# A change to a kernel

A Trainium2 kernel in Tile for eight cores. Each change is traced through the code before it is run; then its result is given, and at the end why.

## The inputs

From the reference program:

~~~python
D_MODEL = 1024
BATCH = 1
SEQ = 256
DEPTH = 4
GRID_W = 64
CTX_LEN = 256
N_MIXERS = 3
N_HEADS = 16
HEAD_DIM = D_MODEL // N_HEADS
WIN_H = 8
WIN_W = 16
CONV_W = 3
POOL_WINDOWS = (2, 4, 8, 16)
N_POOL_GROUPS = len(POOL_WINDOWS)
POOL_GC = D_MODEL // N_POOL_GROUPS
D_FF = ((8 * D_MODEL // 3 + 255) // 256) * 256
N_MOD = 6
EPS = 1e-6
N_LAYERS_A = (DEPTH + 2) // 3
N_LAYERS_B = (DEPTH + 1) // 3
N_LAYERS_C = DEPTH // 3
kernel_name = "hybrid_natten_shortconv_pool_dit"
_drawn_inputs = setup_float32
def setup_float32(seed: int = 0) -> dict:
    key = jax.random.key(0)
    ks = jax.random.split(key, 20)
    D, F = D_MODEL, D_FF
    f32 = jnp.float32
    def nrm(k, shape, s):
        return jax.random.normal(k, shape, f32) * s
    return {
        "x": nrm(ks[0], (BATCH, SEQ, D), 1.0),
        "c": nrm(ks[1], (BATCH, D), 1.0),
        "ctx": nrm(ks[2], (BATCH, CTX_LEN, D), 1.0),
        "c_ctx": nrm(ks[3], (D,), 1.0),
        "adaln_w": nrm(ks[4], (DEPTH, D, N_MOD * D), 0.5 * D ** -0.5),
        "adaln_b": nrm(ks[5], (DEPTH, N_MOD * D), 0.02),
        "norm_mix_g": 1.0 + nrm(ks[6], (DEPTH, D), 0.05),
        "norm_ffn_g": 1.0 + nrm(ks[7], (DEPTH, D), 0.05),
        "ffn_w1": nrm(ks[8], (DEPTH, D, F), D ** -0.5),
        "ffn_w3": nrm(ks[9], (DEPTH, D, F), D ** -0.5),
        "ffn_w2": nrm(ks[10], (DEPTH, F, D), F ** -0.5),
        "na_w_qkv": nrm(ks[11], (N_LAYERS_A, D, 3 * D), D ** -0.5),
        "na_w_o": nrm(ks[12], (N_LAYERS_A, D, D), D ** -0.5),
        "na_rpb": nrm(ks[13], (N_LAYERS_A, N_HEADS, 2 * WIN_H - 1, 2 * WIN_W - 1), 0.2),
        "sc_w_in": nrm(ks[14], (N_LAYERS_B, D, 3 * D), D ** -0.5),
        "sc_conv_w": nrm(ks[15], (N_LAYERS_B, CONV_W, D), CONV_W ** -0.5),
        "sc_w_out": nrm(ks[16], (N_LAYERS_B, D, D), D ** -0.5),
        "pool_w": nrm(ks[17], (N_LAYERS_C, N_POOL_GROUPS, POOL_GC, POOL_GC), POOL_GC ** -0.5),
        "pool_scale": 1.0 + nrm(ks[18], (N_LAYERS_C, D), 0.1),
        "final_g": 1.0 + nrm(ks[19], (D,), 0.05),
    }
def setup_float32(seed=0):
    import zlib
    import numpy as np
    out = dict(_drawn_inputs(seed))
    spreads = {}
    factors = {'na_rpb': 8.0}
    for name, (base, spread) in spreads.items():
        noise = np.random.default_rng([zlib.crc32(name.encode()), seed]).standard_normal(out[name].shape)
        drawn = base * np.exp(spread * noise) if base else spread * noise
        out[name] = __import__('jax').numpy.asarray(drawn.astype(out[name].dtype))
    for name, factor in factors.items():
        out[name] = (out[name] * factor).astype(out[name].dtype)
    return out
def setup_inputs():
    return {k: jnp.asarray(v).astype(jnp.bfloat16) for k, v in setup_float32(0).items()}
~~~

## The kernel

This version passes the check below. Parts that the changes do not touch are left out, as marked.

~~~python
from concourse import mybir
import concourse.bass as bass
BF = mybir.dt.bfloat16
F32 = mybir.dt.float32
AL = mybir.AluOpType
AF = mybir.ActivationFunctionType
AX = mybir.AxisListType
GROUP = [list(range(8))]
S8 = ("core_a", "core_b", "hbm")
EPS = 1e-6
# ... lines 11 to 23 stand in the diff
        "c": (None, S8),
        "ctx": (None, None, S8),
        "c_ctx": (S8,),
        "adaln_w": (None, S8, None),
        "norm_mix_g": (None, S8),
# ... lines 29 to 40 left out
class K:
    def __init__(self, tc, ins, outs, pools):
        self.tc, self.nc, self.ins, self.outs = tc, tc.nc, ins, outs
        self.cst, self.wt, self.ex, self.ac, self.ps = pools
        self.n = 0
        self.pending, self.cc, self.sems, self.wq = {}, {}, {}, []
    def psum(self, shape, tag, dtype=F32):
        self.n += 1
        return self.ps.tile(shape, dtype, name=f"{tag}_{self.n}", tag=tag, bufs={"mm": 4, "big": 2, "msc": 2}[tag])
    def act(self, shape, tag, dtype=F32, bufs=None):
        self.n += 1
        kw = {} if bufs is None else {"bufs": bufs}
        return self.ac.tile(shape, dtype, name=f"{tag}_{self.n}", tag=tag, **kw)
    def raw(self, t):
        return t[:].bitcast(mybir.dt.int32)
    def chan(self, stream, outs, ring=None):
        self.pending[stream] = (list(outs), ring or len(outs))
    def exch(self, out, src, pattern, kind, stream):
        pend = self.pending.pop(stream, None)
        if pend is None:
            self.send(self.cc[stream], out, src, pattern, kind, stream)
            return
        outs, n = pend
        with self.tc.collective(replica_groups=GROUP, shared_outs=[t[:] for t in outs], sems=n, stream=stream) as cc:
            self.cc[stream] = cc
            self.sems[stream] = list(cc.sems)[-len(outs):]
            self.send(cc, out, src, pattern, kind, stream)
    def send(self, cc, out, src, pattern, kind, stream):
# ... lines 69 to 79 stand in the diff
            self.tc.add_manual_dep(i.ins, self.wq[-WINDOW].ins.name,
                                   mybir.DependencyInfo(mybir.DependencyClass.Sync, mybir.DependencyReason.DATA), reason="window")
        self.wq.append(i)
    def setup(self):
        nc, ins, cst = self.nc, self.ins, self.cst
        self.pid = nc.sync.partition_id()
        pid = self.pid
        V = cst.tile([28, 128], BF, name="vecs")
        self.adw = {}
        cT = cst.tile([128, 2], BF, name="cT")
        self.xl = {s: cst.tile([128, 2, 128], BF, name=f"xl_{s}") for s in "cx"}
        q = nc.sync
        nc.scalar.dma_start(out=cT[:, 0:1], in_=ins["c"][0:1, :].rearrange("o p -> p o"))
        q.dma_start(out=cT[:, 1:2], in_=ins["c_ctx"][:].unsqueeze(1))
        self.load_adaln(0, 0, 2)
        q.dma_start(out=self.xl["c"][:], in_=ins["ctx"][0].rearrange("(t p) f -> p t f", p=128))
        q.dma_start(out=V[0:4, :], in_=ins["norm_mix_g"][:, :])
        q.dma_start(
            out=V[4:28, :],
            in_=ins["adaln_b"][:, :].rearrange("l (j c) -> (l j) c", j=6)[:, bass.ds(pid * 128, 128)],
# ... lines 100 to 112 stand in the diff
                                pattern=[[-1, 128]], channel_multiplier=1)
        hot = cst.tile([128, 1], F32, name="hot")
        nc.vector.memset(hot[:], 0.0)
        nc.scalar.activation(hot[:], hot[:], AF.Tanh)
        idb = cst.tile([128, 128], BF, name="idb")
        nc.vector.tensor_copy(idb[:], idf[:])
        self.hotw = cst.tile([128, 512], BF, name="hotw")
        nc.vector.memset(self.hotw[:], 0.25)
        ones = cst.tile([128, 1], BF, name="ones")
        nc.vector.memset(ones[:], 1.0)
        self.idf, self.idb, self.ones = idf, idb, ones
        th = cst.tile([128, 2], F32, name="cth")
        nc.scalar.activation(th[:], cT[:], AF.Tanh, scale=0.5)
        hc = cst.tile([128, 2], F32, name="chalf")
        nc.vector.tensor_scalar(hc[:], cT[:], 0.5, None, AL.mult)
        sc = cst.tile([128, 2], BF, name="silu_c")
        nc.vector.scalar_tensor_tensor(sc[:], th[:], 1.0, hc[:], AL.add, AL.mult)
# ... lines 130 to 133 left out
        self.xT = {}
        self.VT = self.vectors(V, 28)
        self.residual_in("c")
    def residual_in(self, s):
        nc = self.nc
# ... lines 139 to 147 stand in the diff
        nc, cst = self.nc, self.cst
        vps = self.psum([128, n], "msc", BF)
        nc.tensor.transpose(vps[:], V[:, :], self.idb[0:n, 0:n])
        VT = cst.tile([128, n], F32, name=f"VT{n}")
        nc.vector.tensor_copy(VT[:], vps[:])
        return VT
    def vec2(self):
        self.VT2 = self.vectors(self.V2, 9)
        self.taps = self.cst.tile([128, 3, 128], BF, name="taps")
        for i in range(3):
            self.nc.vector.tensor_scalar(self.taps[:, i, :], self.idb[:], self.VT2[:, 5 + i:6 + i], None, AL.mult)
    def load_adaln(self, l, a, b):
        d = self.adw.setdefault(l, {})
# ... lines 161 to 165 left out
    def adaln(self, l, adw, j0, j1):
        nc, n = self.nc, (j1 - j0) * 2
        ps = self.psum([128, 8, n], "msc")
# ... lines 169 to 176 left out
    def adaln_recv(self, l, j0, j1):
        nc, rcv, M = self.nc, self.modr[(l, j0)], self.M[l]
# ... lines 179 to 181 left out
        A = self.A[l]
# ... lines 183 to 190 left out
    def load_cols(self, name, src, parts, js=(0, 1, 2)):
        t = {j: self.wt.tile([128, 8, 128], BF, name=f"{name}{j}", tag=f"w3x{j}", bufs=2) for j in js}
        for j in js:
            for h in range(parts):
                n = 8 // parts
                self.wdma(t[j][:, n * h:n * h + n, :], src[128 * n * h:128 * n * (h + 1), bass.ds(self.pid * 128 + j * 1024, 128)].rearrange("(k p) c -> p k c", p=128))
        return t
# ... lines 198 to 202 left out
    def load_ffn(self, l):
# ... lines 204 to 206 left out
        w2 = self.wt.tile([128, 3, 1024], BF, name=f"w2_{l}", tag="w2", bufs=2)
# ... lines 208 to 219 left out
        for half, dr0 in ((0, 5), (1, 4)):
# ... lines 221 to 224 left out
        for half in range(2):
# ... lines 226 to 232 left out
        for half in range(2):
# ... lines 234 to 238 left out
    def bias(self, lhs):
        for lh in lhs:
            r = self.raw_b[:, lh, :]
            win = bass.AP(tensor=r.tensor, offset=r.offset, ap=[list(r.ap[0]), [31, 6], [1, 64]])
            self.nc.vector.tensor_tensor(self.B[:, lh], win, self.mask[:].unsqueeze(1).to_broadcast([128, 6, 64]), AL.add)
    def pool_consts(self):
        nc, cst = self.nc, self.cst
        self.df = cst.tile([128, 2, T], F32, name="pm_d")
        nc.gpsimd.iota(self.df[:], pattern=[[-128, 2], [1, T]], base=0, channel_multiplier=-1, allow_small_or_imprecise_dtypes=True)
        self.ed = cst.tile([128, 2, 8], F32, name="pm_e")
        for i, (b, st) in enumerate(((0, 1), (8, -1))):
            nc.gpsimd.iota(self.ed[:, i, :], pattern=[[st, 8]], base=b, channel_multiplier=0, allow_small_or_imprecise_dtypes=True)
    def pool_scalars(self):
        nc, cst = self.nc, self.cst
        vp = nc.vector.partition_id()
        self.grp = vp // 2
        tab = cst.tile([128, 4, 4], F32, name="pm_tab")
        for w in range(4):
            h = float(1 << w)
            for i, v in enumerate((h, 1 - h, 2 * h, 0.5 / h)):
                nc.gpsimd.memset(tab[:, w, i:i + 1], v)
# ... lines 260 to 309 stand in the diff
        q = self.act([128, nt], "rs_q", bufs=4)
        nc.vector.tensor_tensor(q[:], y, y, AL.mult)
        v = self.act([128, nt], "rs_v", bufs=4)
        nc.vector.scalar_tensor_tensor(v[:], q[:], -1.0, m[:], AL.mult, AL.mult)
        p = self.act([128, nt], "rs_p", bufs=4)
        nc.vector.scalar_tensor_tensor(p[:], v[:], 4.2, v[:], AL.add, AL.mult)
        p2 = self.act([128, nt], "rs_p2", bufs=4)
        nc.vector.scalar_tensor_tensor(p2[:], p[:], 7.0, v[:], AL.add, AL.mult)
# ... lines 318 to 370 stand in the diff
        v = self.act([128, 2, 128], f"v_{s}", BF, bufs=1)
        for t in range(2):
# ... lines 373 to 396 stand in the diff
        out, prev = [], None
        def finish(p):
            P, sm = p
            r = self.act([128, 1], "rcp", bufs=4)
            nc.vector.reciprocal(r[:], sm[:])
            Pn = self.act([128, W], "Pn", BF, bufs=4)
            nc.vector.tensor_scalar(Pn[:], P[:], r[:], None, AL.mult)
            out.append(Pn)
        for S in tiles:
            if W == 512:
                S = S.rearrange("p a b -> p (a b)")
            nm = self.act([128, 1], "nmax", bufs=4)
            nc.vector.tensor_reduce(nm[:], S, axis=AX.X, op=AL.max, negate=True)
            P = self.act([128, W], "P", BF, bufs=3)
            sm = self.act([128, 1], "psumr", bufs=4)
            nc.scalar.activation(P[:], S, AF.Exp, bias=nm[:], accum_out=sm[:])
            if prev:
                finish(prev)
# ... lines 415 to 493 stand in the diff
        yield "F2"
        gb = gate_a(1, p, half(1, 1))
        gate_b(0, *ga)
        yield "F3"
        p = half(2, 0)
        yield "F4"
        q = half(2, 1)
        gate_b(1, *gb)
# ... lines 502 to 569 stand in the diff
            for k in range(2):
                nc.tensor.matmul(pz[:, t, :], lhsT=us[:, k, t * 128:(t + 1) * 128], rhs=self.W["pw"][:, k, :], start=(k == 0), stop=(k == 1))
        yield "P0"
        for t in range(2):
            nc.scalar.activation(z[:, t, :], pz[:, t, :], AF.Copy, scale=rs[:, t:t + 1])
# ... lines 575 to 659 stand in the diff
            self.nc.tensor.matmul(ps[:], lhsT=self.idb[:], rhs=self.hotw[:], start=True, stop=True)
    def ordered(self, text):
        for tok in text.split():
            st, name = tok.split(".")
# ... lines 664 to 672 left out
    def a0r(self): self.adaln_recv(0, 0, 2)
    def a0b(self): self.adaln(0, self.adw[0], 2, 6)
    def a0br(self): self.adaln_recv(0, 2, 6)
    def a1(self): self.adaln(1, self.adw[1], 0, 6)
    def a1r(self): self.adaln_recv(1, 0, 6)
    def a2(self): self.adaln(2, self.adw[2], 0, 6)
    def a2r(self): self.adaln_recv(2, 0, 6)
    def a3(self): self.adaln(3, self.adw[3], 0, 6)
    def a3r(self): self.adaln_recv(3, 0, 6)
    def b0(self): self.bias((0, 1))
    def b1(self): self.bias((2, 3))
    def load1(self):
# ... lines 685 to 687 left out
    def load1f(self):
        self.W["f1"] = self.load_ffn(1)
    def load2(self):
        self.load_adaln(2, 0, 6)
        self.W["pw"] = self.cst.tile([128, 2, 128], BF, name="pw")
        self.wdma(self.W["pw"][:], self.ins["pool_w"][0, 0].rearrange("(k p) c -> p k c", p=128))
        self.W["f2"] = self.load_ffn(2)
    def load3(self):
        self.load_adaln(3, 0, 6)
        self.W["qkv3"] = self.load_cols("wqkv1", self.ins["na_w_qkv"][1], 4, (1, 2, 0))
        self.W["o3"] = self.load_o("wo1", self.ins["na_w_o"][1])
        self.W["f3"] = self.load_ffn(3)
    def run(self):
        nc, cst, ins = self.nc, self.cst, self.ins
        self.dst, self.W, self.kv, self.Go, self.Z = {}, {}, {}, {}, {}
        self.M = [cst.tile([128, 6, 2], F32, name=f"M{l}") for l in range(4)]
# ... lines 704 to 710 stand in the diff
        self.W["o0"] = self.load_o("wo0", ins["na_w_o"][0])
# ... lines 712 to 729 stand in the diff
            tc.sbuf_pool(name="ex", bufs=1) as ex, tc.sbuf_pool(name="ac", bufs=2) as ac, \
            tc.psum_pool(name="ps", bufs=1) as ps:
        E = mybir.EngineType
        with tc.manual_schedule(engines={E.PE, E.Activation, E.DVE}):
            K(tc, ins, outs, (cst, wt, ex, ac, ps)).run()
~~~

## The check

Each version is built for the chip and then run in the instruction-level simulator with its race detector on. The run must end, and the outputs must be finite and agree with the reference within bounds. A version can fail by a data race, a semaphore race, a deadlock, NaN or inf, wrong values, a read of memory that it has not written, or a refusal by the build. The simulator fills memory that was never written with NaN and refuses most reads of bytes that still belong to an earlier tile. Tile gives a tile its slot at its first write; tiles of one tag take their slots in the order in which the code first writes them, while other ready work may be reordered; a deadlock over slots is found when the kernel is built.

## Change 1, to the kernel above

~~~diff
--- before.py
+++ after.py
@@ -11,13 +11,13 @@
 RS2 = (16 / 5) ** 2
 T = 256
 WINDOW = 4
-NT = {"x": 256, "c": 256, "x0": 128, "x1": 128}
-def width(n):
-    return n + 2 + n // 64
-def tag_of(s):
-    return {"x0": "x", "x1": "c"}.get(s, s)
+NB = {"x": 2, "c": 2, "x0": 1, "x1": 1}
+def home(s, t):
+    return (s, t) if len(s) == 1 else ("x", int(s[1]))
 def si_of(s):
     return 0 if s[0] == "x" else 1
+def shifts(t):
+    return 2 if t == 0 else 0
 def input_shard_spec():
     return {
         "x": (None, None, S8),
@@ -69,11 +69,12 @@
         r = self.sems[stream].pop(0)
         inc = cc.remote_dma_broadcast_einops(self.raw(out), self.raw(src), remote_sem=r, **{kind: pattern})
         cc.wait_inc(r, inc, acquire=[out[:]])
-    def gbuf(self, kind, s):
+    def gbuf(self, kind, s, t):
         self.n += 1
-        w = NT[s] if kind in ("Go", "Z") else width(NT[s])
+        w = 128 if kind in ("Go", "Z") else 130 + shifts(t)
+        hs, ht = home(s, t)
         tag = "G2" if kind == "Gf" else kind
-        return self.ex.tile([128, 8, w], BF, name=f"{kind}{s}_{self.n}", tag=f"{tag}_{tag_of(s)}", bufs=2 if kind[0] == "G" and kind != "Go" else 1)
+        return self.ex.tile([128, 8, w], BF, name=f"{kind}{s}_{self.n}", tag=f"{tag}{ht}_{hs}", bufs=2 if tag in ("Gm", "G2") else 1)
     def wdma(self, out, in_):
         i = self.nc.sync.dma_start(out=out, in_=in_)
         if len(self.wq) >= WINDOW:
@@ -100,13 +101,13 @@
         )
         self.W["qkv0"] = self.load_cols("wqkv0", ins["na_w_qkv"][0], 2, (1,))
         q.dma_start(out=self.xl["x"][:], in_=ins["x"][0].rearrange("(t p) f -> p t f", p=128))
-        self.W["qkv0"].update(self.load_cols("wqkv0", ins["na_w_qkv"][0], 2, (0, 2)))
         V2 = cst.tile([9, 128], BF, name="vecs2")
         q.dma_start(out=V2[0:4, :], in_=ins["norm_ffn_g"][:, :])
         q.dma_start(out=V2[4:5, :], in_=ins["final_g"][:].unsqueeze(0))
         q.dma_start(out=V2[5:8, :], in_=ins["sc_conv_w"][0])
         q.dma_start(out=V2[8:9, :], in_=ins["pool_scale"][0:1, :])
         self.V2 = V2
+        self.W["qkv0"].update(self.load_cols("wqkv0", ins["na_w_qkv"][0], 2, (0, 2)))
         idf = cst.tile([128, 128], F32, name="idf")
         nc.gpsimd.memset(idf[:], 0.0)
         nc.gpsimd.affine_select(out=idf[:], in_=idf[:], compare_op=AL.not_equal, fill=1.0, base=0,
@@ -139,9 +140,10 @@
         pt = self.psum([128, 2, 128], "msc", BF)
         for t in range(2):
             nc.tensor.transpose(pt[:, t, :], self.xl[s][:, t, :], self.idb[:])
-        xt = self.act([128, T], f"xT_{s}", bufs=3)
-        nc.vector.tensor_copy(xt[:], pt[:].rearrange("p a b -> p (a b)"))
-        self.xT[s] = xt[:]
+        for t in range(2):
+            xt = self.act([128, 128], f"xT{t}_{s}", bufs=3)
+            nc.vector.tensor_copy(xt[:], pt[:, t, :])
+            self.xT[s, t] = xt[:]
     def xin(self):
         self.residual_in("x")
     def vectors(self, V, n):
@@ -260,50 +262,58 @@
         self.tab = tab
     def pool_matrix(self):
         nc, cst = self.nc, self.cst
-        h = cst.tile([128, 4], F32, name="pm_h")
+        self.pm_h = h = cst.tile([128, 4], F32, name="pm_h")
         nc.vector.tensor_copy(h[:].unsqueeze(1), self.tab[:, bass.ds(self.grp, 1), :])
         self.PM = cst.tile([128, 2, T], BF, name="PM")
         cnt = cst.tile([128, 2, 8], F32, name="pm_c")
-        inv = cst.tile([128, T], F32, name="pm_i")
+        self.pm_i = inv = cst.tile([128, T], F32, name="pm_i")
         nc.vector.tensor_scalar(cnt[:], self.ed[:], h[:, 0:1], h[:, 2:3], AL.add, AL.min)
         nc.vector.tensor_copy(inv[:, 8:T - 8], h[:, 3:4].to_broadcast([128, T - 16]))
         nc.vector.reciprocal(inv[:, 0:8], cnt[:, 0, :])
         nc.vector.reciprocal(inv[:, T - 8:T], cnt[:, 1, :])
-        for t in range(2):
-            a = self.act([128, T], "t1", bufs=2)
-            b = self.act([128, T], "t3", bufs=2)
-            nc.vector.scalar_tensor_tensor(a[:], self.df[:, t, :], h[:, 0:1], inv[:], AL.is_le, AL.mult)
-            nc.vector.scalar_tensor_tensor(b[:], self.df[:, t, :], h[:, 1:2], a[:], AL.is_ge, AL.mult)
-            d, e = t * 128, (1 - t) * 128
-            nc.vector.tensor_tensor(self.PM[:, t, d:d + 128], b[:, d:d + 128], self.idf[:], AL.subtract)
-            nc.vector.tensor_copy(self.PM[:, t, e:e + 128], b[:, e:e + 128])
+    def pool_rows(self, t):
+        nc, h, inv = self.nc, self.pm_h, self.pm_i
+        a = self.act([128, T], "pm_a", bufs=1)
+        b = self.act([128, T], "pm_b", bufs=1)
+        nc.vector.scalar_tensor_tensor(a[:], self.df[:, t, :], h[:, 0:1], inv[:], AL.is_le, AL.mult)
+        nc.vector.scalar_tensor_tensor(b[:], self.df[:, t, :], h[:, 1:2], a[:], AL.is_ge, AL.mult)
+        d, e = t * 128, (1 - t) * 128
+        nc.vector.tensor_tensor(self.PM[:, t, d:d + 128], b[:, d:d + 128], self.idf[:], AL.subtract)
+        nc.vector.tensor_copy(self.PM[:, t, e:e + 128], b[:, e:e + 128])
+    def pm1(self): self.pool_rows(0)
+    def pm2(self): self.pool_rows(1)
     def norm_prep(self, l, half, s):
-        n = NT[s]
-        P = self.ex.tile([128, width(n)], BF, name=f"P{l}{half}{s}", tag=f"P_{tag_of(s)}", bufs=2)
-        self.nc.vector.tensor_copy(P[:, n:n + 2], self.M[l][:, 3 * half, :])
-        return P
-    def norm_a(self, s, P, scale):
-        nc, xT, n = self.nc, self.xT[s], NT[s]
-        sq = self.act([128, n], "xsq", BF, bufs=2)
+        out = []
+        for t in range(NB[s]):
+            hs, ht = home(s, t)
+            P = self.ex.tile([128, 130 + shifts(t)], BF, name=f"P{l}{half}{s}{t}", tag=f"P{ht}_{hs}", bufs=2)
+            if shifts(t):
+                self.nc.vector.tensor_copy(P[:, 128:130], self.M[l][:, 3 * half, :])
+            out.append(P)
+        return out
+    def norm_a(self, s, t, P, scale):
+        nc, xT = self.nc, self.xT[s, t]
+        sq = self.act([128, 128], "xsq", BF, bufs=4)
         nc.scalar.activation(sq[:], xT, AF.Square)
         if scale is not None:
-            nc.vector.tensor_scalar(P[:, 0:n], xT, scale, None, AL.mult)
+            nc.vector.tensor_scalar(P[:, 0:128], xT, scale, None, AL.mult)
         return sq
-    def norm_send(self, s, P, sq):
-        nc, n = self.nc, NT[s]
-        nt = n // 128
-        pss = self.psum([128, nt], "msc")
-        for t in range(nt):
-            nc.tensor.matmul(pss[:, t:t + 1], lhsT=sq[:, t * 128:(t + 1) * 128], rhs=self.ones[:], start=True, stop=True)
-        nc.vector.tensor_scalar(P[:, n + 2:n + 2 + 2 * nt].bitcast(F32), pss[:], RS2 / 1024, RS2 * EPS / 8, AL.mult, AL.add)
-        G = self.dst[s].pop(0)
+    def norm_send(self, kind, s, t, P, sq):
+        nc = self.nc
+        pss = self.psum([128, 1], "msc")
+        nc.tensor.matmul(pss[:], lhsT=sq[:], rhs=self.ones[:], start=True, stop=True)
+        c = 128 + shifts(t)
+        nc.vector.tensor_scalar(P[:, c:c + 2].bitcast(F32), pss[:], RS2 / 1024, RS2 * EPS / 8, AL.mult, AL.add)
+        G = self.dst[s, kind].pop(0)
         self.exch(G, P, "R p f -> S p R f", "repeat", s)
         return G
-    def rs_col(self, G, s):
-        nc, I32, n = self.nc, mybir.dt.int32, NT[s]
-        nt = n // 128
+    def rs_col(self, G):
+        nc, I32 = self.nc, mybir.dt.int32
+        nt = len(G)
         m = self.act([128, nt], "rs_m", bufs=4)
-        nc.vector.tensor_reduce(m[:], G[:, :, n + 2:n + 2 + 2 * nt].bitcast(F32).rearrange("p r t -> p t r"), axis=AX.X, op=AL.add)
+        for t, g in enumerate(G):
+            c = 128 + shifts(t)
+            nc.vector.tensor_reduce(m[:, t:t + 1], g[:, :, c:c + 2].bitcast(F32).rearrange("p r t -> p t r"), axis=AX.X, op=AL.add)
         yi = self.act([128, nt], "rs_y", I32, bufs=4)
         nc.vector.tensor_scalar(yi[:], m[:].bitcast(I32), -0.5, float(0x5F3759DF), AL.mult, AL.add)
         y = yi[:].bitcast(F32)
@@ -318,53 +328,56 @@
         rs = self.act([128, nt], "rs", bufs=6)
         nc.vector.scalar_tensor_tensor(rs[:], p2[:], 7.0, y, AL.add, AL.mult)
         return rs
-    def rs_row(self, rs, s):
-        nc, n = self.nc, NT[s]
-        rp = self.psum([128, n], "msc")
-        for t in range(n // 128):
-            nc.tensor.matmul(rp[:, t * 128:(t + 1) * 128], lhsT=rs[:, t:t + 1].to_broadcast([128, 128]), rhs=self.idf[:],
-                             start=True, stop=True)
-        R = self.act([128, n], "R", bufs=4)
+    def rs_row(self, rs):
+        nc, nt = self.nc, rs.shape[1]
+        rp = self.psum([128, nt, 128], "msc")
+        for t in range(nt):
+            nc.tensor.matmul(rp[:, t, :], lhsT=rs[:, t:t + 1].to_broadcast([128, 128]), rhs=self.idf[:], start=True, stop=True)
+        R = self.act([128, nt, 128], "R", bufs=4)
         nc.scalar.copy(R[:], rp[:])
         return R
-    def proj(self, G, w_of, s, M=128):
-        nc, n = self.nc, NT[s] + 2
-        ps = self.psum([128, n], "mm")
-        for k in range(8):
-            nc.tensor.matmul(ps[0:M, :], lhsT=w_of(k), rhs=G[:, k, 0:n], start=(k == 0), stop=(k == 7))
+    def proj(self, G, w_of, M=128):
+        nc = self.nc
+        ps = self.psum([128, len(G), 130], "mm")
+        for t, g in enumerate(G):
+            n = 128 + shifts(t)
+            for k in range(8):
+                nc.tensor.matmul(ps[0:M, t, 0:n], lhsT=w_of(k), rhs=g[:, k, 0:n], start=(k == 0), stop=(k == 7))
         return ps
+    def tok(self, ps, M=128):
+        return ps[0:M, :, 0:128]
     def shift(self, ps, s, M=128, scale=None):
-        c = NT[s] + si_of(s)
+        c = 128 + si_of(s)
         b = self.act([128, 1], "b", bufs=12)
         if scale is None:
-            self.nc.scalar.copy(b[0:M, :], ps[0:M, c:c + 1])
+            self.nc.scalar.copy(b[0:M, :], ps[0:M, 0, c:c + 1])
         else:
-            self.nc.scalar.activation(b[0:M, :], ps[0:M, c:c + 1], AF.Copy, scale=scale)
+            self.nc.scalar.activation(b[0:M, :], ps[0:M, 0, c:c + 1], AF.Copy, scale=scale)
         return b
     def qk(self, ps, R, s, nm):
         nc = self.nc
         f = 0.125 if nm == "q" else 1.0
-        t = self.act([128, T], "qk_t", bufs=3)
-        nc.vector.tensor_tensor(t[:], ps[:, 0:T], R[:], AL.mult)
+        t = self.act([128, 2, 128], "qk_t", bufs=3)
+        nc.vector.tensor_tensor(t[:], self.tok(ps), R[:], AL.mult)
         b = self.shift(ps, s, scale=f)
         o = self.act([128, T], f"{nm}_{s}", BF, bufs=1)
-        nc.scalar.activation(o[:], t[:], AF.Identity, bias=b[:], scale=f)
+        nc.scalar.activation(o[:], t[:].rearrange("p a b -> p (a b)"), AF.Identity, bias=b[:], scale=f)
         return o
     def qkv(self, l, s, G, d):
-        nc, c, w = self.nc, T + si_of(s), self.W[f"qkv{l}"]
-        ps = {"k": self.proj(G, lambda k: w[1][:, k, :], s)}
-        rs = self.rs_col(G, s)
+        nc, c, w = self.nc, 128 + si_of(s), self.W[f"qkv{l}"]
+        ps = {"k": self.proj(G, lambda k: w[1][:, k, :])}
+        rs = self.rs_col(G)
         yield "Q0"
         if "q" in d:
-            ps["q"] = self.proj(G, lambda k: w[0][:, k, :], s)
-        R = self.rs_row(rs, s)
+            ps["q"] = self.proj(G, lambda k: w[0][:, k, :])
+        R = self.rs_row(rs)
         for nm in ps:
             d[nm] = self.qk(ps[nm], R, s, nm)
         yield "Q1"
         pv = self.psum([128, 3, 128], "mm")
         for t in (2, 0, 1):
             for k in range(8):
-                lhs = G[:, k, t * 128:(t + 1) * 128] if t < 2 else G[:, k, c:c + 1].to_broadcast([128, 128])
+                lhs = G[t][:, k, 0:128] if t < 2 else G[0][:, k, c:c + 1].to_broadcast([128, 128])
                 nc.tensor.matmul(pv[:, t, :], lhsT=lhs, rhs=w[2][:, k, :], start=(k == 0), stop=(k == 7))
         vb = self.act([128, 128], "vb", bufs=2)
         nc.scalar.copy(vb[:], pv[:, 2, :])
@@ -373,24 +386,26 @@
             nc.vector.scalar_tensor_tensor(v[:, t, :], pv[:, t, :], rs[:, t:t + 1], vb[:], AL.mult, AL.add)
         d["v"] = v
         yield "Q2"
-    def scores(self, q, kvs, lbias, ts):
+    def scores(self, q, kvs, lbias):
         nc = self.nc
         nb = len(kvs)
-        out = []
-        for h in range(2):
-            hs = slice(h * 64, (h + 1) * 64)
-            S = None
-            for i, t in enumerate(ts):
-                if S is None or nb == 2:
-                    S = self.psum([128, 2, T], "mm")
+        out = {}
+        tiles = {}
+        for t in range(2):
+            for h in range(2):
+                hs = slice(h * 64, (h + 1) * 64)
+                key = (h, t) if nb == 2 else t
+                if key not in tiles:
+                    tiles[key] = self.psum([128, 2, T], "mm")
+                S = tiles[key]
                 for j, kv in enumerate(kvs):
                     b = lbias is not None and j == 0
-                    slot = S[:, j if nb == 2 else i, :]
+                    slot = S[:, j if nb == 2 else h, :]
                     nc.tensor.matmul(slot, lhsT=q[hs, t * 128:(t + 1) * 128], rhs=kv["k"][hs, :], start=True, stop=not b)
                     if b:
                         d0 = 2 - 2 * t
                         nc.tensor.matmul(slot, lhsT=self.flip[:], rhs=self.B[:, lbias * 2 + h, d0:d0 + 4, :].rearrange("p a b -> p (a b)"), start=False, stop=True)
-                out.append(S[:] if nb == 2 else S[:, i, :])
+                out[h, t] = S[:] if nb == 2 else S[:, h, :]
         return out
     def softmax(self, tiles, W):
         nc = self.nc
@@ -415,79 +430,83 @@
             prev = (P, sm)
         finish(prev)
         return out
-    def attend(self, s, l, kvs, lbias, ts, engines):
-        nc = self.nc
-        nk, n = 2 * len(kvs), len(ts) * 128
-        S = self.scores(kvs[0]["q"], kvs, lbias, ts)
+    def attend(self, s, l, kvs, lbias):
+        nc = self.nc
+        nk = 2 * len(kvs)
+        S = self.scores(kvs[0]["q"], kvs, lbias)
         yield "A0"
-        m = len(ts)
-        Pn = self.softmax(S[:m], nk * 128)
-        yield "A1"
-        Pn += self.softmax(S[m:], nk * 128)
-        yield "A2"
-        PT = [self.act([128, nk, n], f"PT{h}", BF, bufs=2) for h in range(2)]
-        for h in range(2):
-            for i in range(m):
+        Pn = []
+        for t in range(2):
+            Pn.append(self.softmax([S[0, t], S[1, t]], nk * 128))
+            yield f"A{t + 1}"
+        self.Go[s] = []
+        for t in range(2):
+            PT = []
+            for h in range(2):
                 tp = self.psum([128, nk, 128], "big", BF)
                 for k in range(nk):
-                    nc.tensor.transpose(tp[:, k, :], Pn[m * h + i][:, k * 128:(k + 1) * 128], self.idb[:])
-                cp = nc.scalar.copy if engines[i] == "a" else nc.vector.tensor_copy
-                cp(PT[h][:, :, i * 128:(i + 1) * 128], tp[:])
-            yield f"A{h + 3}"
-        po = self.psum([128, n], "msc")
-        for h in range(2):
-            hs = slice(h * 64, (h + 1) * 64)
-            for k in range(nk):
-                nc.tensor.matmul(po[hs, :], lhsT=kvs[k // 2]["v"][:, k % 2, hs], rhs=PT[h][:, k, :], start=(k == 0), stop=(k == nk - 1))
-        o = self.ex.tile([128, n], BF, name=f"o{l}_{s}", tag=f"o_{tag_of(s)}", bufs=2)
-        nc.vector.tensor_copy(o[:], po[:])
-        self.o_send(o, s)
-        yield "A5"
-    def o_send(self, o, s):
-        self.Go[s] = self.dst[s].pop(0)
-        self.exch(self.Go[s], o, "R p f -> S p R f", "repeat", s)
-    def out_proj(self, w, gate, s):
-        ps = self.psum([128, NT[s]], "msc")
+                    nc.tensor.transpose(tp[:, k, :], Pn[t][h][:, k * 128:(k + 1) * 128], self.idb[:])
+                PT.append(self.act([128, nk, 128], f"PT{h}", BF, bufs=2))
+                (nc.scalar.copy if t == 0 or h == 0 else nc.vector.tensor_copy)(PT[h][:], tp[:])
+            yield f"A{2 * t + 3}"
+            po = self.psum([128, 128], "msc")
+            for h in range(2):
+                hs = slice(h * 64, (h + 1) * 64)
+                for k in range(nk):
+                    nc.tensor.matmul(po[hs, :], lhsT=kvs[k // 2]["v"][:, k % 2, hs], rhs=PT[h][:, k, :], start=(k == 0), stop=(k == nk - 1))
+            o = self.ex.tile([128, 128], BF, name=f"o{l}_{s}{t}", tag=f"o{t}_{s}", bufs=2)
+            nc.vector.tensor_copy(o[:], po[:])
+            self.o_send(o, s, t)
+            yield f"A{2 * t + 4}"
+    def o_send(self, o, s, t):
+        G = self.dst[s, f"Go{t}"].pop(0)
+        self.Go[s].append(G)
+        self.exch(G, o, "R p f -> S p R f", "repeat", s)
+    def out_proj(self, w, gate, s, t):
+        ps = self.psum([128, 128], "msc")
         for k in range(8):
-            self.nc.tensor.matmul(ps[:], lhsT=w[:, k, :], rhs=self.Go[s][:, k, :], start=(k == 0), stop=(k == 7))
-        self.residual(ps, gate, s)
-    def residual(self, ps, gate, s):
-        xn = self.act([128, NT[s]], f"xT_{tag_of(s)}", bufs=3)
-        self.nc.vector.scalar_tensor_tensor(xn[:], ps[:], gate, self.xT[s], AL.mult, AL.add)
-        self.xT[s] = xn[:]
+            self.nc.tensor.matmul(ps[:], lhsT=w[:, k, :], rhs=self.Go[s][t][:, k, :], start=(k == 0), stop=(k == 7))
+        self.residual(ps[:], gate, s, t)
+    def residual(self, ps, gate, s, t):
+        hs, ht = home(s, t)
+        xn = self.act([128, 128], f"xT{ht}_{hs}", bufs=3)
+        self.nc.vector.scalar_tensor_tensor(xn[:], ps, gate, self.xT[s, t], AL.mult, AL.add)
+        self.xT[s, t] = xn[:]
     def ffn(self, l, s, G):
-        nc, n = self.nc, NT[s]
+        nc, nb = self.nc, NB[s]
         w1, w3, w2 = self.W[f"f{l}"]
-        a = [self.act([128, n], f"a{i}_{tag_of(s)}", BF, bufs=1) for i in range(3)]
         rows = (128, 128, 96)
+        own = s if nb == 2 else "xc"[int(s[1])]
+        a = [self.act([128, nb, 128], f"a{i}_{own}", BF, bufs=1) for i in range(3)]
+        wide = [128, nb, 128]
         def gate_a(i, p1, p3):
             m = rows[i]
-            t1 = self.act([128, n], "t1", bufs=2)
-            nc.vector.tensor_tensor(t1[0:m], p1[0:m, 0:n], R[0:m], AL.mult)
-            t3 = self.act([128, n], "t3", bufs=2)
-            nc.vector.tensor_tensor(t3[0:m], p3[0:m, 0:n], R[0:m], AL.mult)
+            t1 = self.act(wide, "t1", bufs=2)
+            nc.vector.tensor_tensor(t1[0:m], self.tok(p1, m), R[0:m], AL.mult)
+            t3 = self.act(wide, "t3", bufs=2)
+            nc.vector.tensor_tensor(t3[0:m], self.tok(p3, m), R[0:m], AL.mult)
             b1, hb = self.shift(p1, s, m), self.shift(p1, s, m, 0.5)
-            h1 = self.act([128, n], "h1", BF, bufs=2)
+            h1 = self.act(wide, "h1", BF, bufs=2)
             nc.scalar.activation(h1[0:m], t1[0:m], AF.Identity, bias=b1[0:m])
-            th = self.act([128, n], "th", bufs=3)
+            th = self.act(wide, "th", bufs=3)
             nc.scalar.activation(th[0:m], t1[0:m], AF.Tanh, bias=hb[0:m], scale=0.5)
             b3 = self.shift(p3, s, m)
-            h3 = self.act([128, n], "h3", BF, bufs=2)
+            h3 = self.act(wide, "h3", BF, bufs=2)
             nc.scalar.activation(h3[0:m], t3[0:m], AF.Identity, bias=b3[0:m])
             return h1, h3, th
         def gate_b(i, h1, h3, th):
             m = rows[i]
-            g = self.act([128, n], "g", BF, bufs=2)
+            g = self.act(wide, "g", BF, bufs=2)
             nc.vector.tensor_tensor(g[0:m], h1[0:m], h3[0:m], AL.mult)
             nc.vector.scalar_tensor_tensor(a[i][0:m], th[0:m], 1.0, g[0:m], AL.add, AL.mult)
         def half(i, j):
             m, w = rows[i], (w1, w3)[j]
-            return self.proj(G, lambda k: w[:, k, i * 128:i * 128 + m], s, m)
+            return self.proj(G, lambda k: w[:, k, i * 128:i * 128 + m], m)
         p = half(0, 0)
-        rs = self.rs_col(G, s)
+        rs = self.rs_col(G)
         yield "F0"
         p = p, half(0, 1)
-        R = self.rs_row(rs, s)
+        R = self.rs_row(rs)
         ga = gate_a(0, *p)
         yield "F1"
         p = half(1, 0)
@@ -502,68 +521,76 @@
         yield "F5"
         ga = gate_a(2, p, q)
         yield "F6"
-        Y = self.ex.tile([128, 8, n], BF, name=f"Y{l}{s}", tag=f"Y_{tag_of(s)}", bufs=1)
-        per = 512 // n
-        banks = [self.psum([128, per, n], ("big", "mm")[i % 2]) for i in range(8 // per)]
-        for kts in ((0, 1), (2,)):
+        banks = [[self.psum([128, 4, 128], tag) for tag in ("big", "mm")] for _ in range(nb)]
+        def down(t, kts):
             for mt in range(8):
-                b, o = divmod(mt, per)
+                b, o = divmod(mt, 4)
                 for kt in kts:
                     m = rows[kt]
-                    nc.tensor.matmul(banks[b][:, o, :], lhsT=w2[0:m, kt, mt * 128:(mt + 1) * 128], rhs=a[kt][0:m],
-                                     start=(kt == 0 and o == 0), stop=(kt == 2 and o == per - 1))
-                if kt == 2 and o == per - 1:
-                    cp = nc.scalar.copy if b % 2 == 0 else nc.vector.tensor_copy
-                    cp(Y[:, per * b:per * b + per, :], banks[b][:])
-            if kts == (0, 1):
-                gate_b(2, *ga)
-                yield "G0"
-        self.Z[s] = self.dst[s].pop(0)
-        self.exch(self.Z[s], Y, "R p S f -> S p R f", "rearrange", s)
-        yield "G1"
-    def ffn_sum(self, l, s):
+                    nc.tensor.matmul(banks[t][b][:, o, :], lhsT=w2[0:m, kt, mt * 128:(mt + 1) * 128], rhs=a[kt][0:m, t, :],
+                                     start=(kt == 0 and o == 0), stop=(kt == 2 and o == 3))
+        for t in range(nb):
+            down(t, (0, 1))
+        gate_b(2, *ga)
+        yield "G"
+        self.Z[s] = []
+        for t in range(nb):
+            hs, ht = home(s, t)
+            down(t, (2,))
+            Y = self.ex.tile([128, 8, 128], BF, name=f"Y{l}{s}{t}", tag=f"Y{ht}_{hs}", bufs=1)
+            nc.scalar.copy(Y[:, 0:4, :], banks[t][0][:])
+            nc.vector.tensor_copy(Y[:, 4:8, :], banks[t][1][:])
+            Z = self.dst[s, f"Z{t}"].pop(0)
+            self.exch(Z, Y, "R p S f -> S p R f", "rearrange", s)
+            self.Z[s].append(Z)
+            yield f"H{t}"
+    def ffn_sum(self, l, s, t):
         nc, si = self.nc, si_of(s)
-        ps = self.psum([128, NT[s]], "msc")
+        ps = self.psum([128, 128], "msc")
         for k in range(8):
-            nc.tensor.matmul(ps[:], lhsT=self.idb[:], rhs=self.Z[s][:, k, :], start=(k == 0), stop=(k == 7))
-        self.residual(ps, self.A[l][:, 5, si:si + 1], s)
+            nc.tensor.matmul(ps[:], lhsT=self.idb[:], rhs=self.Z[s][t][:, k, :], start=(k == 0), stop=(k == 7))
+        self.residual(ps[:], self.A[l][:, 5, si:si + 1], s, t)
     def conv(self, G, s, win):
         nc = self.nc
-        VT = self.VT
-        pc = self.proj(G, lambda k: win[1][:, k, :], s)
-        rs = self.rs_col(G, s)
+        pc = self.proj(G, lambda k: win[1][:, k, :])
+        rs = self.rs_col(G)
         yield "Q0"
-        pv = self.proj(G, lambda k: win[2][:, k, :], s)
-        R = self.rs_row(rs, s)
-        tcv = self.act([128, T], "t1", bufs=2)
-        nc.vector.tensor_tensor(tcv[:], pc[:, 0:T], R[:], AL.mult)
-        tv = self.act([128, T], "t3", bufs=2)
-        nc.vector.tensor_tensor(tv[:], pv[:, 0:T], R[:], AL.mult)
+        pv = self.proj(G, lambda k: win[2][:, k, :])
+        R = self.rs_row(rs)
+        wide = [128, 2, 128]
+        tcv = self.act(wide, "t1", bufs=2)
+        nc.vector.tensor_tensor(tcv[:], self.tok(pc), R[:], AL.mult)
+        tv = self.act(wide, "t3", bufs=2)
+        nc.vector.tensor_tensor(tv[:], self.tok(pv), R[:], AL.mult)
         bc, bv = self.shift(pc, s), self.shift(pv, s)
-        gc = self.act([128, T], "gc", BF, bufs=2)
+        gc = self.act(wide, "gc", BF, bufs=2)
         nc.scalar.activation(gc[:], tcv[:], AF.Identity, bias=bc[:])
         cv = self.act([128, T + 2], "cv", BF, bufs=2)
         nc.vector.memset(cv[:, 0:1], 0.0)
         nc.vector.memset(cv[:, T + 1:T + 2], 0.0)
-        nc.vector.scalar_tensor_tensor(cv[:, 1:T + 1], tv[:], bv[:], gc[:], AL.add, AL.mult)
+        flat = "p a b -> p (a b)"
+        nc.vector.scalar_tensor_tensor(cv[:, 1:T + 1], tv[:].rearrange(flat), bv[:], gc[:].rearrange(flat), AL.add, AL.mult)
         yield "Q1"
-        pb = self.proj(G, lambda k: win[0][:, k, :], s)
-        tb = self.act([128, T], "th", bufs=3)
-        nc.vector.tensor_tensor(tb[:], pb[:, 0:T], R[:], AL.mult)
+        pb = self.proj(G, lambda k: win[0][:, k, :])
+        tb = self.act(wide, "th", bufs=3)
+        nc.vector.tensor_tensor(tb[:], self.tok(pb), R[:], AL.mult)
         bb = self.shift(pb, s)
         yield "Q2"
         pt = self.psum([128, T], "msc")
         for i in range(3):
             nc.tensor.matmul(pt[:], lhsT=self.taps[:, i, :], rhs=cv[:, i:i + T], start=(i == 0), stop=(i == 2))
-        o = self.ex.tile([128, T], BF, name=f"oc_{s}", tag=f"o_{s}", bufs=2)
-        nc.vector.scalar_tensor_tensor(o[:], tb[:], bb[:], pt[:], AL.add, AL.mult)
-        self.o_send(o, s)
+        self.Go[s] = []
+        for t in range(2):
+            o = self.ex.tile([128, 128], BF, name=f"oc_{s}{t}", tag=f"o{t}_{s}", bufs=2)
+            nc.vector.scalar_tensor_tensor(o[:], tb[:, t, :], bb[:], pt[:, t * 128:(t + 1) * 128], AL.add, AL.mult)
+            self.o_send(o, s, t)
         yield "Q3"
     def poolmix(self, G, s):
         nc, si = self.nc, si_of(s)
         us = self.act([128, 2, T], "usel", BF, bufs=2)
-        nc.vector.tensor_copy(us[:], G[:, bass.ds(self.grp * 2, 2), 0:T])
-        rs = self.rs_col(G, s)
+        for t in range(2):
+            nc.vector.tensor_copy(us[:, :, t * 128:(t + 1) * 128], G[t][:, bass.ds(self.grp * 2, 2), 0:128])
+        rs = self.rs_col(G)
         z = self.act([128, 2, 128], "z", BF, bufs=2)
         pz = self.psum([128, 2, 128], "msc")
         for t in range(2):
@@ -575,85 +602,92 @@
         ps = self.psum([128, T], "msc")
         for t in range(2):
             nc.tensor.matmul(ps[:], lhsT=z[:, t, :], rhs=self.PM[:, t, :], start=(t == 0), stop=(t == 1))
-        self.residual(ps, self.A[2][:, 2, si:si + 1], s)
-    def final(self, t):
-        s = f"x{t}"
-        nc, xT = self.nc, self.xT[s]
-        P = self.ex.tile([128, width(128)], BF, name=f"Pf{t}", tag=f"P_{tag_of(s)}", bufs=2)
+        return ps
+    def final(self, s, t):
+        nc = self.nc
+        hs, ht = home(s, t)
+        P = self.ex.tile([128, 132], BF, name=f"Pf{s}", tag=f"P{ht}_{hs}", bufs=2)
         nc.vector.memset(P[:, 128:130], 0.0)
-        self.ffn_sum(3, s)
-        xT = self.xT[s]
-        sq = self.norm_a(s, P, None)
+        self.ffn_sum(3, s, t)
+        sq = self.norm_a(s, t, P, None)
         u = self.act([128, 128], "uf", BF, bufs=2)
-        nc.vector.tensor_scalar(u[:], xT, self.VT2[:, 4:5], None, AL.mult)
+        nc.vector.tensor_scalar(u[:], self.xT[s, t], self.VT2[:, 4:5], None, AL.mult)
         yield "S"
         pt = self.psum([128, 128], "big", BF)
         nc.tensor.transpose(pt[:], u[:], self.idb[:])
         nc.vector.tensor_copy(P[:, 0:128], pt[:])
-        G = self.norm_send(s, P, sq)
+        G = self.norm_send("Gf0", s, t, P, sq)
         yield "N"
-        rs = self.rs_col(G, s)
+        rs = self.rs_col([G])
         O = self.act([128, 8, 128], "O", BF, bufs=2)
         nc.vector.tensor_scalar(O[:, 0:6], G[:, 0:6, 0:128], rs[:], None, AL.mult)
         nc.scalar.activation(O[:, 6:8], G[:, 6:8, 0:128], AF.Copy, scale=rs[:])
-        nc.sync.dma_start(out=self.outs[0][0, t * 128:(t + 1) * 128, :], in_=O[:].rearrange("p r f -> p (r f)"))
+        nc.sync.dma_start(out=self.outs[0][0, ht * 128:(ht + 1) * 128, :], in_=O[:].rearrange("p r f -> p (r f)"))
         yield "E"
     def phase(self, i, s):
-        kinds = (("Gm",), ("Go", "G2", "Z", "Gm"), ("Go", "G2", "Z", "Gm", "G2"), ("Z", "Gm"), ("Go", "G2", "Z", "Gf"))[i]
-        self.dst[s] = [self.gbuf(k, s) for k in kinds]
-        self.chan(s, self.dst[s])
+        kinds = (("Gm",), ("Go", "G2", "Z", "Gm"), ("Go", "G2", "Z", "Gm", "G2"), ("Z", "Gm"), ("Go",), ("G2", "Z", "Gf"))[i]
+        outs = []
+        for k in kinds:
+            for t in range(NB[s]):
+                G = self.gbuf(k, s, t)
+                self.dst.setdefault((s, f"{k}{t}"), []).append(G)
+                outs.append(G)
+        self.chan(s, outs)
+    def norm(self, kind, s, P, scale, before, names):
+        sq = []
+        for t in range(NB[s]):
+            before(t)
+            sq.append(self.norm_a(s, t, P[t], scale))
+            yield f"{names[0]}{t}"
+        G = []
+        for t in range(NB[s]):
+            G.append(self.norm_send(f"{kind}{t}", s, t, P[t], sq[t]))
+            yield f"{names[1]}{t}"
+        return G
     def stream(self, s):
         si = si_of(s)
         self.phase(0, s)
         for l in range(4):
             last = l == 3
+            M, A = self.M[l], self.A[l]
             P = self.norm_prep(l, 0, s)
-            if l:
-                self.ffn_sum(l - 1, s)
-            sq = self.norm_a(s, P, self.A[l][:, 1, si:si + 1])
-            yield "S"
-            G = self.norm_send(s, P, sq)
-            yield "N1"
+            before = (lambda t: self.ffn_sum(l - 1, s, t)) if l else (lambda t: None)
+            G = yield from self.norm("Gm", s, P, A[:, 1, si:si + 1], before, "SN")
             if l in (0, 3):
                 kv = self.kv.setdefault(l, {})
                 d = kv.setdefault(s, {})
-                if not last:
-                    self.phase(1, s)
                 if not (last and s == "c"):
+                    self.phase(4 if last else 1, s)
                     d["q"] = None
                 yield from self.qkv(l, s, G, d)
+                if last and s == "c":
+                    return
+                yield from self.attend(s, l, [d, kv["c"]] if s == "x" else [d], l // 3 if s == "x" else None)
                 if last:
                     return
-                yield from self.attend(s, l, [d, kv["c"]] if s == "x" else [d], 0 if s == "x" else None, (0, 1), "av")
             elif l == 1:
                 self.phase(2, s)
                 yield from self.conv(G, s, self.W["win"])
             P = self.norm_prep(l, 1, s)
             if l == 2:
-                yield from self.poolmix(G, s)
+                ps = yield from self.poolmix(G, s)
+                before = lambda t: self.residual(ps[:, t * 128:(t + 1) * 128], M[:, 2, si:si + 1], s, t)
             else:
-                self.out_proj(self.W[f"o{l}"], self.M[l][:, 2, si:si + 1], s)
-            sq = self.norm_a(s, P, self.A[l][:, 4, si:si + 1])
-            yield "O"
-            G = self.norm_send(s, P, sq)
-            yield "N2"
+                before = lambda t: self.out_proj(self.W[f"o{l}"], M[:, 2, si:si + 1], s, t)
+            G = yield from self.norm("G2", s, P, A[:, 4, si:si + 1], before, "OM")
             if l == 2:
                 self.phase(3, s)
             yield from self.ffn(l, s, G)
     def block(self, t):
         s = f"x{t}"
-        kv, M, A = self.kv[3], self.M[3], self.A[3]
-        self.xT[s] = self.xT["x"][:, t * 128:(t + 1) * 128]
-        self.phase(4, s)
-        yield from self.attend(s, 3, [kv["x"], kv["c"]], 1, (t,), "av"[t])
+        M, A = self.M[3], self.A[3]
+        self.xT[s, 0] = self.xT["x", t]
+        self.Go[s] = [self.Go["x"][t]]
+        self.phase(5, s)
         P = self.norm_prep(3, 1, s)
-        self.out_proj(self.W["o3"], M[:, 2, 0:1], s)
-        sq = self.norm_a(s, P, A[:, 4, 0:1])
-        yield "O"
-        G = self.norm_send(s, P, sq)
-        yield "N2"
+        G = yield from self.norm("G2", s, P, A[:, 4, 0:1], lambda _: self.out_proj(self.W["o3"], M[:, 2, 0:1], s, 0), "OM")
         yield from self.ffn(3, s, G)
-        yield from self.final(t)
+        yield from self.final(s, 0)
     def warm(self, n):
         ps = self.psum([128, 512], "msc")
         for _ in range(n):
@@ -704,7 +738,7 @@
         self.A = [cst.tile([128, 6, 2], F32, name=f"A{l}") for l in range(4)]
         self.modr = {k: self.ex.tile([128, 8, n * 2], F32, name=f"modr{k[0]}_{k[1]}")
                      for k, n in (((0, 0), 2), ((0, 2), 4), ((1, 0), 6), ((2, 0), 6), ((3, 0), 6))}
-        self.chan("m", self.modr.values(), ring=40)
+        self.chan("m", self.modr.values(), ring=72)
         self.setup()
         self.load_adaln(0, 2, 6)
         self.bias_consts()
@@ -712,18 +746,17 @@
         self.W["f0"] = self.load_ffn(0)
         self.gen = {"c": self.stream("c"), "x": self.stream("x"), "x0": self.block(0), "x1": self.block(1)}
         self.ordered("""
-            w.3 m.a0r c.S w.1 c.N1 m.xin x.S m.load1 w.3 x.N1 m.vec2 m.pool_matrix w.2
-            c.Q0,Q1,Q2 c.A0 x.Q0 c.A1 x.Q1 c.A2 m.a0b m.b0 x.Q2 c.A3,A4,A5 x.A0,A1 m.a0br c.O x.A2 c.N2 x.A3,A4,A5
-            c.F0,F1,F2 x.O c.F3 x.N2 c.F4,F5,F6,G0 m.a1 c.G1 m.load1f
-            x.F0,F1 m.a1r x.F2,F3 c.S x.F4,F5 c.N1 x.F6,G0 m.b1 x.G1
-            m.load2 c.Q0,Q1 x.S c.Q2 x.N1 c.Q3 w.6 c.O x.Q0 c.N2 x.Q1,Q2,Q3
-            c.F0,F1,F2 x.O c.F3 x.N2 c.F4,F5,F6,G0 m.a2 c.G1
-            x.F0,F1 m.a2r x.F2,F3 m.load3 c.S x.F4,F5 c.N1 x.F6,G0,G1 c.P0 w.2 c.O m.a3 c.N2 x.S c.F0 x.N1
-            c.F1,F2,F3 x.P0 m.a3r c.F4 x.O c.F5 x.N2 c.F6,G0,G1
-            x.F0,F1,F2,F3 c.S x.F4,F5 c.N1 x.F6,G0,G1
-            c.Q0,Q1,Q2 x.S w.3 x.N1 w.6 x.Q0,Q1,Q2
-            x0.A0 x1.A0 x0.A1,A2 w.5 x0.A3,A4 x1.A1,A2 w.2 x0.A5 w.2 x1.A3,A4,A5 x0.O w.2 x0.N2 x1.O w.2 x1.N2
-            x0.F0,F1,F2,F3,F4,F5,F6 x1.F0,F1 x0.G0,G1 x1.F2,F3,F4,F5 x0.S x1.F6,G0 x0.N x1.G1 x0.E x1.S,N,E
+            w.3 m.a0r c.S0,S1 w.1 c.N0,N1 m.xin x.S0,S1 m.load1 w.3 x.N0,N1 w.3
+            c.Q0,Q1,Q2 c.A0,A1 x.Q0 c.A2 x.Q1 c.A3 m.b0 x.Q2 c.A4,A5,A6 m.vec2 m.a0b x.A0,A1 m.a0br c.O0,O1 x.A2 c.M0,M1 x.A3,A4,A5,A6
+            c.F0,F1 x.O0,O1 c.F2 x.M0,M1 c.F3,F4 m.a1 c.F5,F6,G m.pool_matrix c.H0,H1 m.load1f
+            x.F0,F1 m.a1r x.F2 c.S0,S1 x.F3 c.N0,N1 x.F4,F5,F6 m.pm1 c.Q0,Q1,Q2 x.G m.pm2 c.Q3 x.H0,H1
+            m.load2 w.2 c.O0,O1 w.2 x.S0 c.M0,M1 x.S1 w.3 x.N0,N1
+            c.F0,F1 x.Q0 c.F2 x.Q1 c.F3 x.Q2 c.F4 x.Q3 c.F5,F6 m.a2 c.G x.O0,O1 c.H0 x.M0,M1 c.H1 m.b1
+            x.F0,F1 m.a2r x.F2,F3 m.load3 c.S0,S1 x.F4 c.N0,N1 x.F5,F6,G c.P0 x.H0,H1 c.O0,O1 m.a3 c.M0,M1 w.2 x.S0,S1 c.F0 x.N0,N1
+            c.F1,F2,F3 x.P0 m.a3r c.F4 x.O0,O1 c.F5 x.M0,M1 c.F6,G,H0,H1
+            x.F0,F1,F2,F3 c.S0,S1 x.F4 c.N0,N1 x.F5,F6,G c.Q0,Q1 x.H0,H1 c.Q2 w.3 x.S0,S1 w.3 x.N0,N1 w.6
+            x.Q0,Q1,Q2 x.A0,A1 w.3 x.A2 w.3 x.A3 w.2 x.A4 w.2 x.A5,A6 x0.O0 w.2 x0.M0 x1.O0 w.2 x1.M0 w.3
+            x0.F0,F1,F2,F3 x1.F0,F1 x0.F4,F5,F6 x1.F2,F3 x0.G,H0 x1.F4,F5,F6 x0.S x1.G x0.N x1.H0 x0.E w.4 x1.S,N,E
         """)
 def kernel(tc, ins, outs):
     with tc.sbuf_pool(name="cst", bufs=1) as cst, tc.sbuf_pool(name="wt", bufs=1) as wt, \
~~~

### Trace

1. Hunks in order.
   - Helpers: `NB`, `home` and `shifts` replace `NT` and `width`.
   - `gbuf` makes one [128, 8, 128..132] tile per token block t, tags such as `G20_x`.
   - The loads of `V2` move before the second `load_cols`.
   - `residual_in` keeps `self.xT[s, t]`.
   - `pool_matrix` is split into `pool_rows`, with tags `pm_a` and `pm_b`.
   - `norm_*`, `rs_col`, `rs_row` and `proj` go per block.
   - `scores` and `attend` are reordered, with new PSUM tile keys.
   - `ffn` splits its banks and `Z` per block; `conv`, `poolmix`, `final`, `phase`, `norm`, `stream` and `block` follow.
   - The ring goes from 40 to 72, and the order text changes.

2. Exchange widths. For t=0, `w = 130 + 2` = 132: tokens 0..127, two shift columns 128..129, and the fp32 sum in 130..131. For t=1, w = 130 and the sum is in 128..129. `norm_send` writes `c = 128 + shifts(t)` to c+2, and `rs_col` reads the same c. `norm_prep` fills 128:130 only where `shifts(t)` is nonzero. In `block("x1")`, NB is 1, so the inner t is 0 and the width is 132, while `home` selects the tags of block 1; a tag's slot takes the maximum size. Every byte sent has a writer under the same index.

3. Semaphores and destinations. Phase 2 lists Go0, Go1, G20, G21, Z0, Z1, Gm0, Gm1, G20, G21. The sends are two in `conv`, then M0, M1, H0, H1, N0, N1, M0, M1: ten against ten, in the same order. Phase 4 gives Go0, Go1, used at A4 and A6. Phase 5 gives G20, Z0, Gf0, each popped once. Does ring 72 cover the total? c uses 2+8+10+4 = 24, x uses 26, the blocks 3+3, and m 5: 61. The old total of 37 also sat under 40. The list of each phase is empty before the next overwrites it.

4. Does any exchange buffer recur before its reader? `Go` has one slot. Its layer 0 tile is read by `out_proj` in O0/O1, and the layer 1 collective opens at Q3. `G2` runs slots 0, 1, 0, 1, with `Gf` on 0, whose layer 2 tile `ffn` finished reading. `Z` is read in `ffn_sum` before the next H0. Closed by those reads.

5. `proj` in PSUM: [128, 2, 130] fp32 is 1040 bytes, one bank. Block 0 runs k=0..7, then block 1 starts. The second start clears bits over the bank, not data, and block 0's group has ended. `shift` reads `ps[0:M, 0, c]` with c 128 or 129, both written because block 0 has n=130. `tok` skips columns 128 and 129 of block 1, which were never written.

6. `down`: with nb=2 the banks are two `big` and two `mm`, each [128, 4, 128] fp32 = 2048 bytes. The start is only at kt=0, o=0; o=1..3 find bits clear and overwrite; kt=1 and kt=2 add. During c.G to c.H1 the interleaved x.O and x.M use `msc`. At x1.G, `big` holds one and x0.N takes the second. The slots suffice.

7. Tag `h1` has two slots. Near the end, x0.F6 holds one, x1.F1 holds one, and x1.F3 calls `gate_a(1, ...)` before `gate_b(0, *ga)`. Is that a cycle? The blocked write `h1` is on ScalarE. On VectorE the order is t1, t3, then `gate_b(0)`, whose inputs come from the earlier `gate_a(0)`. None of these needs the blocked write, so `gate_b(0)` runs and frees the slot. The order is per engine, so a stall results, and no cycle appears in the printed lines.

8. `Pn` has four slots and one attention fills all four by A2. c.A6 precedes x.A1 in the text, so they do not meet. `x.A0` takes four `mm` banks; c's score tiles and x's projections were consumed by then.

9. `scores` for stream c. `len(kvs)` is 1, so nb=1 and `key = (h, t) if nb == 2 else t`. The loops run t outside and h inside.
   - t=0, h=0: key 0 is absent, a `mm` bank is allocated; the slot is `S[:, 0, :]`, columns 0..255, bytes 0..1023. The matmul takes `q[0:64, 0:128]` and `k[0:64, :]`.
   - t=0, h=1: key 0 is present, so the same bank; the slot is `S[:, 1, :]`, bytes 1024..2047. The matmul takes `q[64:128, 0:128]` and `k[64:128, :]`.
   - t=1 repeats this in a second bank.
   
   [128, 2, 256] fp32 is exactly 2048 bytes, so both heads of a block write one bank on all 128 partitions.

10. Is that pair ordered by anything? The operands of head 0 start at SBUF partition 0 and those of head 1 at 64, so the row tiles are (0,0) and (64,0), with K=64 each. `lbias` is None for c, so no full-height flip matmul stands between them: `stop=not b` is True and the next instruction on TensorE is the other row tile. The Trainium skill's tensor engine page says that matmuls on distinct row groups run concurrently, starting about 4 ns apart; its order guarantee covers starts and ends, not exclusion in between. With 256 columns each, both stream outputs together.

11. The Trainium skill's PSUM page states that different row tiles cannot access the same bank at the same time, that software must synchronise them, and that two such writes in one bank × quadrant raise a collision at four or more columns. Disjoint columns do not help. Tile gives two TensorE instructions queue order only, which is not enough across row tiles. No semaphore, no read by another engine and no separate tile lies between the two matmuls.

12. How the removed lines kept this apart: `for h in range(2)` set `S = None` per head, so a bank held two blocks of one head, both on one row tile. The reorder removes that separation. For x, nb=2 and key `(h, t)` still gives each head its own bank, so only c's attention in layer 0 is affected.

13. The remaining places. `po[hs, :]` uses K=128 with different column tiles in disjoint quadrants, which is allowed. In `poolmix`, `ps` is read in consecutive O0, O1. `pm_a` and `pm_b` with one slot are read on VectorE, in order, before the second `pool_rows`. `VT2` is made in `m.vec2` before `m.a0br` or `final` needs it; `taps` likewise before `c.Q3`.

14. Weighing. The `h1` stall of step 7 is only a possible slowdown. The pair in step 9 is issued back to back on every schedule at c.A0, early in the run, with nothing to order the two writes into one bank. The forecast is a PSUM bank conflict between the two heads' score matmuls, reported as a data race.

Verdict before the run: it fails with a data race (chance of passing: 7 in 100).

### Result

The version failed with a data race.

~~~text
concourse.bass_interp.WorkerRaceCondition: Worker process crashed during simulation: 1 (exit code 1), 2 (exit code 1), 3 (exit code 1), 4 (exit code 1), 5 (exit code 1), 6 (exit code 1), 7 (exit code 1), 8 (exit code 1)
Worker 1 raised bass_rust.PsumBankConflict: PSUM bank conflict (core 0): PE WRITE(mm_54_512) and the earlier PE WRITE(mm_54_512) both use PSUM bank 3, partitions 0-31, and nothing orders them: the earlier instruction is PE instruction #186 and engine PE is only synchronized with PE instructions through #136. PSUM collision: two Tensor Engine matmuls from different row tiles (stationary operands at SBUF partitions 0 and 64, tiling mode 64x128) write the same PSUM bank quadrant (partitions 0-127 and 0-127) without ordering. The PE array runs different row tiles of one tiling mode concurrently; o [cut]
Prior Instruction I-513 :  PE Matmult out=[dt.float32@mm_54_512_set:[[512, 128], [1, 256]]] in=[dt.bfloat16@k_c_47_474_set:[[256, 64], [1, 256]], dt.bfloat16@q_c_50_480_set:[[256, 64], [1, 128]]] start_tensor_calc=True stop_tensor_calc=True tile_size=(64, 128) tile_position=(0, 0) ldweights=False  layer=timed_kernel
Current Instruction I-514 :  PE Matmult out=[dt.float32@mm_54_512_set+256:[[512, 128], [1, 256]]] in=[dt.bfloat16@k_c_47_474_set+16384:[[256, 64], [1, 256]], dt.bfloat16@q_c_50_480_set+16384:[[256, 64], [1, 128]]] start_tensor_calc=True stop_tensor_calc=True tile_size=(64, 128) tile_position=(64, 0) ldweights=False  update:S[PE_88]+=2 layer=timed_kernel
Prior Instruction Traceback:
File "kernel.py", line 767, in kernel
K(tc, ins, outs, (cst, wt, ex, ac, ps)).run()
File "kernel.py", line 748, in run
self.ordered("""
File "kernel.py", line 705, in ordered
got = next(self.gen[st])
~~~

## Trying a fix

Steps 9 to 11 found it: `mm_54_512` in PSUM bank 3 is key 0; I-513 (k_c, q_c, position (0, 0)) is head 0, and I-514 (offset 256, position (64, 0)) is head 1. A repair needs one bank per head and the block as column index.

~~~diff
--- before.py
+++ after.py
@@ -395,5 +395,5 @@
             for h in range(2):
                 hs = slice(h * 64, (h + 1) * 64)
-                key = (h, t) if nb == 2 else t
+                key = (h, t) if nb == 2 else h
                 if key not in tiles:
                     tiles[key] = self.psum([128, 2, T], "mm")
@@ -401,10 +401,10 @@
                 for j, kv in enumerate(kvs):
                     b = lbias is not None and j == 0
-                    slot = S[:, j if nb == 2 else h, :]
+                    slot = S[:, j if nb == 2 else t, :]
                     nc.tensor.matmul(slot, lhsT=q[hs, t * 128:(t + 1) * 128], rhs=kv["k"][hs, :], start=True, stop=not b)
                     if b:
                         d0 = 2 - 2 * t
                         nc.tensor.matmul(slot, lhsT=self.flip[:], rhs=self.B[:, lbias * 2 + h, d0:d0 + 4, :].rearrange("p a b -> p (a b)"), start=False, stop=True)
-                out[h, t] = S[:] if nb == 2 else S[:, h, :]
+                out[h, t] = S[:] if nb == 2 else S[:, t, :]
         return out
     def softmax(self, tiles, W):
~~~

Each of c's two `mm` banks now takes one row tile only, the two blocks in disjoint columns, and queue order suffices there. The count stays at two banks; both are held until c.A2, which comes before x.Q1 and x.Q2 take theirs, so no slot cycle appears. Each start follows a closed group. The first fault stopped the run at layer 0, so a race or wrong value in the later per-block exchanges may still be hidden. Chance of passing: 82 in 100.

The patched version gave wrong values.

~~~text
AssertionError: relative error 2.757620e-02 > 2e-2
assert 0.027576196282420355 < 0.02
~~~

### A second try, on top of the first

The first fault is gone: no bank conflict is reported and the run reaches the comparison, where a second fault shows that the first one hid. The message gives only a relative error of 0.0276 against 0.02, so its cause is inferred from the diff. The removed line of `poolmix` gated its residual by `self.A[2][:, 2, si:si + 1]`; the change moved that residual into the `before` of `stream` for l == 2 and wrote `M[:, 2, si:si + 1]`. The left-out lines of `adaln_recv` likely fold `pool_scale`, row 8 of `V2`, into that column of A. It is drawn as 1 plus 0.1 times a normal, so leaving it out gives a small, finite error. The repair must restore A at this gate. The out_proj gates used M before too, and `ffn_sum` still uses A, so both stay.

~~~diff
--- before.py
+++ after.py
@@ -672,5 +672,5 @@
             if l == 2:
                 ps = yield from self.poolmix(G, s)
-                before = lambda t: self.residual(ps[:, t * 128:(t + 1) * 128], M[:, 2, si:si + 1], s, t)
+                before = lambda t: self.residual(ps[:, t * 128:(t + 1) * 128], A[:, 2, si:si + 1], s, t)
             else:
                 before = lambda t: self.out_proj(self.W[f"o{l}"], M[:, 2, si:si + 1], s, t)
~~~

In this branch `A` is `self.A[2]`, and the lambda runs in the same iteration, so both streams get the gate that the passing kernel used. m.a2r stands before c.O0 and x.O0 of layer 2, so the column is written in time. No tile, slot or semaphore changes. A missing factor of about a tenth on one mixer fits an error just over the bound; a further slip in the values remains possible. Chance of passing: 93 in 100.

The patched version passed the check.

The passing run confirms that the gate was the remaining fault, since the two runs differ in that one line; the patched version was not run on a chip. It does not confirm that `pool_scale` is folded into A, a guess at left-out lines. The two patches together cure both faults. The banks give up one thing: each now holds both blocks, so neither frees before c.A2. The first try said that a repair needs one bank per head; one bank per head and block, as x has, would also keep the row tiles apart, but would take four banks in place of two.

## Why change 1 failed

Different row tiles of one tiling mode must not write one quadrant of one PSUM bank at once, even at disjoint columns, and software must order them; queue order does not. The rule stands in the message and in the Trainium skill's PSUM page. Before the change, `S = None` per head kept each of c's score banks on one row tile.

The fault is not the simulator's alone: the page records a collision error on trn2 at four or more fp32 columns, and these writes have 256.

The runs showed a second fault. A residual moved to another function must keep its gate: A and M are separate tables, and column 2 of one does not stand for column 2 of the other. Before the change, `poolmix` itself named `self.A[2]`.

The trace in hindsight. The forecast was right, and steps 9 to 11 decided it.

The recounts hold: 24 + 26 + 6 + 5 = 61 against ring 72, formerly 37 against 40, and 2048 bytes per score bank.

Step 13 passed over one edit in the pooling layer: the gate `self.A[2][:, 2, si:si + 1]` became `M[:, 2, si:si + 1]`. The first patched run ended with wrong values, and the patched version, which puts `A` back, passed. What separates A from M there stands in left-out lines. The first failure came before any value was compared, so it could not show this.

A deadlock over slots is found at the build, and this version reached the simulator, so step 7 was right that `h1` makes no cycle. The patched version ran to its end; no run measured whether the stall occurs.

To carry over. When a loop reorder regroups matmul outputs into shared PSUM tiles, list for each bank the start partitions of the stationary operands. Two different row tiles of one tiling mode that write the same quadrant of one bank with nothing but queue order between them conflict even at disjoint columns. When a line moves to another function, compare its operands name by name: an early failure can hide a wrong value behind it.
